# A change to a kernel

A Trainium2 kernel in raw Bass. Each change is traced through the code before it is run; then its result is given, and at the end why.

## The inputs

From the reference program:

~~~python
D_MODEL = 1024
BATCH = 1
SEQ = 256
DEPTH = 2
CHUNK = 64
N_MIXERS = 2
N_SSD_LAYERS = (DEPTH + 1) // 2
N_ATTN_LAYERS = DEPTH // 2
EPS = 1e-6
SSD_EXPAND = 2
SSD_D_INNER = SSD_EXPAND * D_MODEL
SSD_HEAD_DIM = 64
SSD_HEADS = SSD_D_INNER // SSD_HEAD_DIM
SSD_GROUPS = 4
SSD_HEADS_PER_GROUP = SSD_HEADS // SSD_GROUPS
SSD_STATE = 128
SSD_CONV = 4
SSD_CONV_CH = SSD_D_INNER + 2 * SSD_GROUPS * SSD_STATE
SSD_IN = SSD_D_INNER + SSD_CONV_CH + SSD_HEADS
ATTN_HEADS = 8
ATTN_HEAD_DIM = D_MODEL // ATTN_HEADS // 2
ATTN_V_DIM = 2 * ATTN_HEAD_DIM
ATTN_IN = 3 * D_MODEL
ROPE_THETA = 500000.0
ROPE_DIM = ATTN_HEAD_DIM // 4
Q_BLOCK = 128
D_FF = 2816
FFN_CONV = 3
HEAD_DIM = 64
MOBA_HEADS = D_MODEL // (2 * HEAD_DIM)
NSA_HEADS = D_MODEL // (2 * HEAD_DIM)
NSA_KV_GROUPS = 2
NSA_HPG = NSA_HEADS // NSA_KV_GROUPS
MOBA_BLOCK = 256
MOBA_TOPK = 3
CMP_LEN = 32
CMP_STRIDE = 16
SLC_BLOCK = 64
SLC_TOPN = 16
WINDOW = 512
Q_CHUNK = 128
RMS_EPS = 1e-6
NEG = -1e9
def setup_inputs(seed=0):
    out = dict(first_inputs(seed))
    for name, value in second_inputs(seed + 1).items():
        if name != "x":
            out[name + "_2"] = value
    return out
def setup_inputs(seed=0):
    import zlib
    import numpy as np
    out = dict(_drawn_inputs(seed))
    spreads = {}
    factors = {'ssd_conv_b': 3.223,
     'attn_q_norm_g': 3.396,
     'attn_k_norm_g': 3.476,
     'attn_lk1': 3.623,
     'attn_lq2': 2.825,
     'attn_lk2': 5.681,
     'attn_subln_g': 3.458,
     'ffn_conv_b': 4.284,
     'b_ada_2': 3.351,
     'pe_k_2': 25.615,
     'pe_v_2': 3.009}
    for name, (base, spread) in spreads.items():
        noise = np.random.default_rng([zlib.crc32(name.encode()), seed]).standard_normal(out[name].shape)
        drawn = base * np.exp(spread * noise) if base else spread * noise
        out[name] = __import__('jax').numpy.asarray(drawn.astype(out[name].dtype))
    for name, factor in factors.items():
        out[name] = (out[name] * factor).astype(out[name].dtype)
    return out
~~~

## The kernel

This version passes the check below. Parts that the changes do not touch are left out, as marked.

~~~python
from contextlib import ExitStack
import math
import numpy as np
import concourse.bass as bass
from concourse import mybir
F32 = mybir.dt.float32
F32R = mybir.dt.float32r
I32 = mybir.dt.int32
ALU = mybir.AluOpType
ACT = mybir.ActivationFunctionType
AX = mybir.AxisListType
P = 128
S = 256
# ... lines 14 to 17 left out
SSD_INNER, SSD_HEADS, SSD_GROUPS, SSD_P, SSD_N, SSD_TAPS = 2048, 32, 4, 64, 128, 4
XS_TILES = SSD_INNER // P
CONV_TILES = XS_TILES + 2 * SSD_GROUPS
# ... lines 21 to 54 left out
def _const(name, n):
    CONSTS[name] = (CONSTS.get("_n", 0), n)
    CONSTS["_n"] = CONSTS.get("_n", 0) + n
# ... lines 58 to 64 left out
        at, n = CONSTS[name]
# ... lines 66 to 103 left out
GT = XS_TILES // SSD_GROUPS
Z_PAIRS = OUT_PAIRS = XS_TILES // 2
RAW_SLOTS, SPLIT_SLOTS, GU_SLOTS, ADA_SLOTS = 4, 5, 6, 2
LEAD = SPLIT_SLOTS - 1
# ... lines 108 to 110 left out
BC_TILES = 2 * SSD_GROUPS
SCAN_FROM = CONV_TILES - 5
IN_ORDER = (list(range(BC_TILES + GT)) + list(range(CONV_TILES, CONV_TILES + GT)) + list(range(BC_TILES + GT, SCAN_FROM + 1))
            + [CONV_TILES + GT, CONV_TILES + GT + 1] + list(range(SCAN_FROM + 1, CONV_TILES)))
# ... lines 115 to 121 stand in the diff
ATTN_ITEMS = [(what, i) for g in range(KD // 2) for what, i in (("qk", 2 * g), ("qk", 2 * g + 1), ("qk", KD + 2 * g),
                                                               ("qk", KD + 2 * g + 1), ("v", g))]
QK = [i for what, i in ATTN_ITEMS if what == "qk"]
QK_AT = {m: n for n, m in enumerate(QK)}
ATTN_FIRST = 8
ATTN_FILL = {h: [ATTN_FIRST + 2 * h, ATTN_FIRST + 2 * h + 1] for h in range(A_HEADS - 2)}
# ... lines 128 to 137 left out
H_FILL = ((0, "qz", 8), (1, "qz", 9), (2, "qz", 4), (2, "qz", 5), (3, "vm", 0), (4, "qz", 10), (5, "qz", 11),
# ... lines 139 to 144 left out
def weight_chunks():
    plan = [("w_dt", 0, 1, KD * P)]
    plan += [("w_ssd_in", m // 2, 2, KD * P) for m in IN_ORDER[0::2]]
    for _, what, n in CORE_FILL:
        plan.append(("w_ssd_in", CONV_TILES // 2 + n, 2, KD * P) if what == "z" else ("w_ssd_out", n, 2, D))
    plan += [("w_ssd_out", n, 2, D) for n in OUT_REST]
# ... lines 151 to 165 left out
        for what, i in CORE_CHUNKS:
# ... lines 167 to 171 left out
def raw_counts():
    counts, slots = [], [0] * RAW_SLOTS
    for c, (name, _, units, _) in enumerate(CHUNKS):
        slots[c % RAW_SLOTS] += 16 * (2 * units if "outk" in name else 1)
        counts.append(slots[c % RAW_SLOTS])
# ... lines 177 to 179 left out
UNIT_OF = {(CHUNKS[c][0], 2 * CHUNKS[c][1] + part): u for u, (c, part) in enumerate(UNITS)}
# ... lines 181 to 197 left out
OPERAND0 = {"ssd": 0, "ffn0": XS_TILES, "attn": XS_TILES + FF_TILES, "ffn1": XS_TILES + FF_TILES + KD,
            "hyb0": XS_TILES + 2 * FF_TILES + KD, "hyb1": XS_TILES + 2 * FF_TILES + 2 * KD}
OPERAND_UNIT = [UNIT_OF[name, k] for name, n in (
    ("w_ssd_out", XS_TILES), ("w_down0", FF_TILES), ("w_attn_outk", KD), ("w_down1", FF_TILES), ("w_outk0", KD),
    ("w_outk1", KD)) for k in range(n)]
END_OF = {name: n for n, name in enumerate(OPERAND0)}
def other_loads():
    begins = []
    for layer in range(DEPTH):
        up = f"w_up{layer}"
        begins += [((UNIT_OF[up, 0]), ("ada", layer, j)) for j in range(ADA_SLOTS)]
        for m, steps in ADA_AT.items():
            begins += [(UNIT_OF[up, m] + 1, ("ada", layer, s // ADA_TILES + ADA_SLOTS)) for s in steps
# ... lines 211 to 215 left out
    for unit, what in sorted(begins, key=lambda x: x[0]):
# ... lines 217 to 228 left out
def ring_order():
    yield "banks", range(8)
    yield ("sum", N_MIX0), ("rstd", 2 * N_MIX0 + 1)
# ... lines 232 to 236 left out
    for m in IN_ORDER:
        yield ("in", m), ("tap", 3 * (m + 1)) if m < CONV_TILES else ("z", m - CONV_TILES + 1)
# ... lines 239 to 243 left out
                yield ("dec", h), ("exp", 2 * h + 1)
    for h in range(SSD_HEADS):
        g, i = divmod(h, GROUP_HEADS)
        if i == GROUP_HEADS - AHEAD - 1 and g + 1 < SSD_GROUPS:
# ... lines 248 to 262 stand in the diff
    yield "sums", N_FFN0
    def ffn(layer, n):
        for m in range(2 * FF_TILES):
            yield (("up", layer, m), lay_count("ups", layer, m + 1) if m < FIRST_UP else lay_count("ftap", layer, 2 * (m + 1)),
                   m + 1 if 3 <= m < FIRST_UP else None)
            if m == 2:
                yield ("sum", n), ("rstd", 2 * n + 1)
            if DOWN_AT.get(m) == 0:
# ... lines 271 to 274 left out
    for i in range(len(ATTN_ITEMS) + 1):
        if i == 3:
            yield ("sum", N_MIX1), ("rstd", 2 * N_MIX1 + 1)
# ... lines 278 to 293 left out
    for layer in range(DEPTH):
        yield "banks", (2, 3, 6, 7)
        yield ("sum", N_HYB0 + layer), ("rstd", 2 * (N_HYB0 + layer) + 1)
# ... lines 297 to 314 left out
        for _, what, i in H_FILL:
            yield (what, layer, i), lay_count("qz", layer, QZ_COUNT[i]) if what == "qz" else lay_count("vm", layer, i + 1)
def ring_plan():
    plan, last, banks, turn = {}, {}, (), 0
    for key, what, *at in ring_order():
        if key == "banks":
            banks, turn = tuple(what), 0
        elif key == "sums":
            last.update({4 + i: ("res", KD * (what - 1) + 2 * (i + 1)) for i in range(4)})
        elif key == "free":
# ... lines 325 to 334 left out
def build_program(nc, d):
    ctx = ExitStack()
    with ctx:
# ... lines 338 to 340 left out
        def sem(name):
            if name not in sems:
                sems[name] = ctx.enter_context(nc.semaphore("s_" + name))
            return sems[name]
# ... lines 345 to 349 left out
        g_hi, g_lo = sb("g_hi", [P, GU_SLOTS * S], F32R), sb("g_lo", [P, GU_SLOTS * S], F32R)
# ... lines 351 to 355 left out
        small = sb("small", [P, 64])
# ... lines 357 to 363 left out
        bank = [ctx.enter_context(nc.psum_tensor(f"bank{i}", [P, 512], F32)) for i in range(8)]
# ... lines 365 to 368 left out
        def par(name, at=0, n=1, rows=P):
            o = PARAMS[name][0] + at
            return params_sb[0:rows, o:o + n]
        def con(name, at=0, n=None, rows=P):
# ... lines 373 to 377 left out
        class Region:
            def __init__(self, at=0):
                self.at = at
            def get(self, n):
                a = arena[:, self.at:self.at + n]
                self.at += n
                assert self.at <= ARENA, self.at
                return a
            def slots(self, count, n):
                return [self.get(n) for _ in range(count)]
        def diagonal(a):
            return a.rearrange("p (b q) -> p b q", q=P)[:, 0:3:2]
        eps_col = small[:, 0:1]
        ident = con("ident")
        r = Region()
        z_sb, xs_sb = r.get(XS_TILES * S), r.get(XS_TILES * S)
        b_sb, c_sb = r.get(SSD_GROUPS * S), r.get(SSD_GROUPS * S)
        in_acc = r.slots(4, S)
        cb_slot = r.slots(2, 3 * P)
        ms_sb = r.get(S)
        xt_slot = r.slots(2, TT * GT * P)
        tok = r.get(5 * SSD_HEADS)
        head_slot = r.slots(HEAD_SLOTS - 5, 3 * P) + [sq[:, i * 3 * P:(i + 1) * 3 * P] for i in range(5)]
# ... lines 401 to 404 left out
        conv_out = ([tile(b_sb, g) for g in range(SSD_GROUPS)] + [tile(c_sb, g) for g in range(SSD_GROUPS)]
                    + [tile(xs_sb, k) for k in range(XS_TILES)])
        conv_col = [XS_TILES + g for g in range(2 * SSD_GROUPS)] + list(range(XS_TILES))
        r = Region()
        f_up, f_acc, f_gate, f_prod = r.slots(FIRST_UP, S), r.slots(6, S), r.slots(2, S), r.slots(3, S)
        ada_c = r.get(D)
        ada_raw = r.slots(ADA_SLOTS, ADA_TILES * D)
        ada_sums = r.get(ADA_STEPS)
        r = Region()
# ... lines 414 to 420 stand in the diff
        qn_sb, qm_sb, km_sb = r.get(4 * S), r.get(4 * S), r.get(4 * S)
        zs = r.get(8 * S)
        kd_sb = r.get(4 * S).rearrange("p (k g s) -> p k g s", k=2, g=2)
        vm, vsw = r.get(TT * 512), r.get(TT * VSG)
        kc_pair, vc_pair = r.get(H_GROUPS * 2 * CMP_W), r.get(H_HEADS * HD)
        gates = r.get(TT * 24)
        W8 = H_HEADS * CMP_W
        pc, pcT = r.get(TT * W8), r.get(TT * W8)
        st = r.get(TT * 2 * H_HEADS)
        h_scratch = r.at
        slab = [r.get(3 * S), r.get(3 * S)]
        ck, ck2, gel = r.get(2 * CMP_PAIRS * HD), r.get(2 * HD), r.get(2 * 64)
        r = Region(h_scratch)
        b_e, b_p, b_n = r.slots(2, 4 * S), r.slots(2, 4 * S), r.slots(2, 8)
# ... lines 435 to 453 left out
        def norms_before(n):
            return KD * sum(i not in LATE for i in range(n))
        def before_last(count, name):
            return UNIT_OF[name, count - 1] + LEAD - 1
        def sum_count(n, who):
            return sum(len(added(t, who)) for t in NORM_ADDS[0:n + 1])
# ... lines 460 to 486 left out
        def tensor_program():
# ... lines 488 to 490 left out
            def ring(key):
                at, before = RING[key]
                if before is not None:
                    pe.wait_ge(sem(before[0]), before[1])
                return bank[at]
            def accumulators(name):
                for signal, count in RING[name]:
                    pe.wait_ge(sem(signal), count)
            def project(us, outs, made=None, freed=False):
                for k in range(KD):
                    for u, out in zip(us, outs):
                        wh, wl = hi_of(u)[:, k * P:(k + 1) * P], lo_of(u)[:, k * P:(k + 1) * P]
                        if k == 0:
                            pe.wait_ge(sem("whi"), u + 1)
                        if made is not None:
                            pe.wait_ge(sem("hhi"), operands(*made, k))
                        mm(out, wh, tile(h_hi, k), k == 0, False)
                        if made is not None:
                            pe.wait_ge(sem("hlo"), operands(*made, k))
                        mm(out, wh, tile(h_lo, k), False, False)
                        if k == 0:
                            pe.wait_ge(sem("wlo"), u + 1)
                        last = mm(out, wl, tile(h_hi, k), False, k == KD - 1)
                        if k == KD - 1:
                            last.then_inc(sem("unit"), 1)
                        elif freed:
                            last.then_inc(sem("hfree"), 1)
# ... lines 518 to 541 left out
            def out_step(u, g, slot, first, acc=(4, 5, 6, 7)):
                out_wait(u, g)
                for m in range(KD):
                    t = out_product(m, u, slot, first, False, acc)
                t.then_inc(sem("unit"), 1)
# ... lines 547 to 573 left out
            def ssd_projections():
                norm_sum(N_MIX0)
                project([UNIT_OF["w_dt", 0]], [ring("dt")[:, 0:S]], (N_MIX0, True))
                project([UNIT_OF["w_ssd_in", m] for m in IN_ORDER[0:3]], [ring(("in", m))[:, 0:S] for m in IN_ORDER[0:3]])
                for m in IN_ORDER[3:]:
                    project([UNIT_OF["w_ssd_in", m]], [ring(("in", m))[:, 0:S]])
                    if m == 3:
                        b = ring("turn")
# ... lines 582 to 591 left out
            def open_group(g):
                b = ring(("cb", g))
                bg, cg = tile(b_sb, g), tile(c_sb, g)
                pe.wait_ge(sem("silu"), BC_TILES + GT * (g + 1))
                mm(b[:, 0:S], bg[:, 0:P], cg, True, True)
                mm(b[:, S:S + P], bg[:, P:S], cg[:, P:S], False, True).then_inc(sem("cbm"), 1)
                for tt in range(TT):
                    b = ring(("xt", g, tt))
                    for j in range(GT):
                        t = pe.transpose(b[:, j * P:(j + 1) * P], tile(xs_sb, g * GT + j, tt * P, (tt + 1) * P), ident)
                    t.then_inc(sem("xtm"), 1)
            def decays(h):
                b = ring(("dec", h))
# ... lines 605 to 610 left out
            def head_y(h):
                g, i = divmod(h, GROUP_HEADS)
                half, k = h % 2, h // 2
                b = ring(("y", k)) if half == 0 else bank[RING["y", k][0]]
# ... lines 615 to 621 left out
                mm(b[rows, P:S], xt[:, GT * P + c0:GT * P + c0 + SSD_P], mt[:, S:S + P], False,
                   True).then_inc(sem("yh"), 1)
            def group_sum(g):
                b = ring(("gsum", g))[:, 0:S]
                pe.wait_ge(sem("gadd"), (GT - 1) * (g + 1))
                mm(b, ones[:, :], tile(xs_sb, g * GT), True, True).then_inc(sem("gsum"), 1)
            def ssd_scan():
                for h in range(SSD_HEADS):
                    g, i = divmod(h, GROUP_HEADS)
                    if i == GROUP_HEADS - AHEAD - 1 and g + 1 < SSD_GROUPS:
# ... lines 632 to 650 stand in the diff
                        out_step(UNIT_OF["w_ssd_out", k], k, k % GU_SLOTS, k == 0)
                    if n == OUT_REST[0]:
                        group_sum(SSD_GROUPS - 1)
                ks = (XS_TILES - 2, XS_TILES - 1)
                out_finish([UNIT_OF["w_ssd_out", k] for k in ks], ks, [k % GU_SLOTS for k in ks])
            def ffn(layer, n):
# ... lines 657 to 661 left out
                project([up(0), up(1), up(2)], [ring(("up", layer, m))[:, 0:S] for m in range(3)], (n, False))
                norm_sum(n)
                for m in range(3, 2 * FF_TILES):
                    project([up(m)], [ring(("up", layer, m))[:, 0:S]], (n, True) if m == FIRST_UP else None, m == FIRST_UP - 1)
                    if m in DOWN_AT:
                        if DOWN_AT[m] == 0:
                            accumulators(f"ffn{layer}")
                        for i in (2 * DOWN_AT[m], 2 * DOWN_AT[m] + 1):
                            out_step(down(i), g0 + i, (g0 + i) % GU_SLOTS, i == 0)
                last = (FF_TILES - 2, FF_TILES - 1)
                out_finish([down(i) for i in last], [g0 + i for i in last], [(g0 + i) % GU_SLOTS for i in last])
            def attn_items(first, last):
                u0, v0 = UNIT_OF["w_attn_in", 0], UNIT_OF["w_attn_v", 0]
                for i in range(first, last):
                    if i < len(ATTN_ITEMS):
                        what, m = ATTN_ITEMS[i]
                        if i == 0:
                            ms = [m for _, m in ATTN_ITEMS[0:3]]
                            project([UNIT_OF["w_attn_in", m] for m in ms], [ring(("qk", m))[:, 0:S] for m in ms], (N_MIX1, False))
                            norm_sum(N_MIX1)
                        elif what == "qk" and i >= 3:
                            project([UNIT_OF["w_attn_in", m]], [ring(("qk", m))[:, 0:S]])
                        elif what == "v":
                            project_rows(UNIT_OF["w_attn_v", 2 * m], [ring(("v", m, tt))[:, 0:S] for tt in range(TT)], S)
                    heads, turns = trailing(i)
                    for n in heads:
                        b = ring(("heads", n))[:, 0:S]
                        pe.wait_ge(sem("qsq"), n + 1)
                        mm(b, con("block_ones"), qk_sq[n % 6], True, True).then_inc(sem("headm"), 1)
                    for n in turns:
                        b = ring(("rot", n))[:, 0:S]
                        pe.wait_ge(sem("qn"), n + 1)
                        mm(b, con("rope_perm"), tile(q_sb if QK[n] < KD else k_sb, QK[n] % KD), True,
                           True).then_inc(sem("rotm"), 1)
            def attn_core():
# ... lines 697 to 710 left out
                    for n, (qb, kt) in enumerate(((0, 0), (1, 0), (1, 1))):
                        t = pe.transpose(bank[2][:, n * P:(n + 1) * P], a_e[h % 2][:, qb * S + kt * P:qb * S + (kt + 1) * P], ident)
                    t.then_inc(sem("atr"), 1)
                def values(h):
# ... lines 715 to 721 stand in the diff
                def mean_square(h):
                    pe.wait_ge(sem("aosq"), h + 1)
                    mm(bank[3][:, S:2 * S], ones[:, :], o_sq[h % 2], True, True).then_inc(sem("aosum"), 1)
                def out(k):
# ... lines 726 to 729 left out
                    out_step(UNIT_OF["w_attn_outk", k], g, g % GU_SLOTS, k == 0)
                attn_items(0, ATTN_FIRST)
                for h in range(A_HEADS - 2):
                    scores(h)
                    fills = ATTN_FILL[h]
                    attn_items(fills[0], fills[0] + 1)
# ... lines 736 to 739 left out
                    attn_items(fills[1], fills[1] + 1)
# ... lines 741 to 744 left out
                attn_items(len(ATTN_ITEMS), len(ATTN_ITEMS) + 1)
# ... lines 746 to 764 left out
                out_finish([UNIT_OF["w_attn_outk", KD - 1]], [g], [g % GU_SLOTS])
            def hybrid_projections(layer):
                norm_sum(N_HYB0 + layer)
                u0 = UNIT_OF[f"w_kv{layer}", 0]
                project([u0, u0 + 1, u0 + 2], [ring(("kv", layer, m))[:, 0:S] for m in range(3)], (N_HYB0 + layer, True))
                project([u0 + 3], [ring(("kv", layer, 3))[:, 0:S]])
                project_rows(UNIT_OF[f"w_vsg{layer}", 0], [ring(("vsg", layer, tt))[:, 0:VSG] for tt in range(TT)], VSG)
                for i in range(2):
                    b = ring(("cmp", layer, i))
# ... lines 774 to 781 left out
                def q_tiles(ms):
                    for m in ms:
                        project([UNIT_OF[f"w_qz{layer}", m]], [ring(("qz", layer, m))[:, 0:S]])
# ... lines 785 to 807 left out
            def hybrid_core(layer):
# ... lines 809 to 892 left out
                for n in range(HC_UNITS):
                    scores(n)
                    fills = [(what, i) for at, what, i in H_FILL if at == n]
# ... lines 896 to 929 left out
        def scalar_program():
# ... lines 931 to 937 left out
            def ahead(u):
                while at_unit[0] <= min(u, len(UNITS) - 1):
                    v = at_unit[0]
                    c, part = UNITS[v]
                    if part == 0:
                        act.wait_ge(sem(f"raw{c % RAW_SLOTS}"), RAW_COUNT[c])
                    if v >= SPLIT_SLOTS:
                        act.wait_ge(sem("unit"), v - SPLIT_SLOTS + 1)
                    act.activation(hi_of(v), raw_of(v), ACT.Copy).then_inc(sem("whi"), 1)
                    at_unit[0] += 1
# ... lines 948 to 966 left out
            def gu_split(g, full, ready, count):
                act.wait_ge(sem(ready), count)
                if g >= GU_SLOTS:
                    act.wait_ge(sem("unit"), OPERAND_UNIT[g - GU_SLOTS] + 1)
                act.activation(tile(g_hi, g % GU_SLOTS), full, ACT.Copy).then_inc(sem("ghi"), 1)
            def out_split(k):
                gu_split(k, tile(z_sb, k), "nrm", k + 1)
            def ssd_projections():
# ... lines 975 to 983 left out
                for part in range(2):
                    act.activation(sel[part * hT:(part + 1) * hT, :], con("ident", 0, hT, hT), ACT.Copy).then_inc(sem("consts_r"), 1)
# ... lines 986 to 991 left out
                act.activation(small[0:hT, 1:2], par("a_log", rows=hT), ACT.Exp).then_inc(sem("dta"), 1)
# ... lines 993 to 996 left out
                for m in IN_ORDER:
                    u = UNIT_OF["w_ssd_in", m]
                    ahead(u + LEAD)
                    if m == 2:
                        act.wait_ge(sem("dt"), 16)
                        act.activation(acs_hi, acs, ACT.Copy).then_inc(sem("dta"), 1)
                    if m < CONV_TILES:
# ... lines 1004 to 1006 left out
                        act.activation(in_acc[m % 4], bank[RING["in", m][0]][:, 0:S], ACT.Identity,
                                       bias=par("ssd_conv", SSD_TAPS * CONV_TILES + conv_col[m]),
                                       scale=par("ssd_conv", (SSD_TAPS - 1) * CONV_TILES + conv_col[m])
# ... lines 1010 to 1012 left out
                    else:
                        z_tile(m - CONV_TILES)
                    if m == CONV_TILES + GT - 1:
# ... lines 1016 to 1024 left out
                conv_silu(CONV_TILES - 1)
            def z_tile(k):
                m = CONV_TILES + k
                if k == 0:
                    act.wait_ge(sem("dt"), 18)
                act.wait_ge(sem("unit"), UNIT_OF["w_ssd_in", m] + 1)
                act.activation(tile(z_sb, k), bank[RING["in", m][0]][:, 0:S], ACT.Copy).then_inc(sem("z"), 1)
            def open_group(g):
                for tt in range(TT):
# ... lines 1034 to 1036 left out
                    act.activation(xt_slot[g % 2][:, tt * GT * P:(tt + 1) * GT * P], bank[RING["xt", g, tt][0]][:, :],
                                   ACT.Copy).then_inc(sem("xt"), 1)
# ... lines 1039 to 1045 left out
            def silu_group(g):
                table(SILU)
                act.wait_ge(sem("z"), GT * (g + 1))
                zg = z_sb[:, g * GT * S:(g + 1) * GT * S]
# ... lines 1050 to 1053 left out
            def group_norm(g):
                table(LOG_EXP)
                act.wait_ge(sem("gsum"), g + 1)
                if g:
                    act.wait_ge(sem("nrm"), GT * g)
                act.activation(ms_sb, bank[RING["gsum", g][0]][:, 0:S], ACT.Ln, bias=eps_col,
                               scale=1.0 / (GT * P)).then_inc(sem("gms"), 1)
                act.wait_ge(sem("gms"), 2 * g + 1)
                act.activation(ms_sb, ms_sb, ACT.Exp, scale=-0.5).then_inc(sem("gms"), 1)
# ... lines 1063 to 1072 stand in the diff
                        decays(h + AHEAD)
                    if h and h % 2 == 0:
# ... lines 1075 to 1089 stand in the diff
                for n in OUT_REST:
                    if n == OUT_REST[1]:
                        group_norm(SSD_GROUPS - 1)
                    if n + 1 in OUT_REST:
                        out_split(2 * n + 2)
                        out_split(2 * n + 3)
                    for k in (2 * n, 2 * n + 1):
                        ahead(min(UNIT_OF["w_ssd_out", k] + LEAD, before_last(XS_TILES, "w_ssd_out")))
                for m in range(KD):
                    residual_square(N_FFN0, m)
                ahead(UNIT_OF["w_ssd_out", XS_TILES - 1] + LEAD)
# ... lines 1101 to 1153 left out
            def attn_items(first, last):
                for i in range(first, last):
                    if i < len(ATTN_ITEMS):
                        what, m = ATTN_ITEMS[i]
                        if what == "qk":
                            n = QK_AT[m]
                            ahead(UNIT_OF["w_attn_in", m] + LEAD + 1)
                            act.wait_ge(sem("qraw"), n + 1)
                            if n >= 6:
                                act.wait_ge(sem("rot"), 2 * (n - 5))
                            act.activation(qk_sq[n % 6], tile(q_sb if m < KD else k_sb, m % KD), ACT.Square).then_inc(sem("qsq"), 1)
                        else:
                            u = UNIT_OF["w_attn_v", 2 * m + 1]
                            ahead(u + LEAD)
                            act.wait_ge(sem("unit"), u + 1)
                            for tt in range(TT):
                                act.activation(v_sb[:, tt * D + m * S:tt * D + (m + 1) * S], bank[RING["v", m, tt][0]][:, 0:S],
                                               ACT.Identity, bias=0.0, scale=rstd_sb[:, S + tt:S + tt + 1]).then_inc(sem("v"), 1)
                            ahead(u + LEAD + 1)
                    for n in trailing(i)[0]:
                        rs = qk_rs[n % 3]
                        act.wait_ge(sem("headm"), n + 1)
                        if n >= 3:
                            act.wait_ge(sem("qn"), n - 2)
                        act.activation(rs, bank[RING["heads", n][0]][:, 0:S], ACT.Ln, bias=eps_col,
                                       scale=1.0 / HD).then_inc(sem("qrs"), 1)
                        act.wait_ge(sem("qrs"), 2 * n + 1)
                        act.activation(rs, rs, ACT.Exp, scale=-0.5).then_inc(sem("qrs"), 1)
            def attn_core():
# ... lines 1183 to 1188 left out
                def turned_copy(h):
                    act.wait_ge(sem("atr"), h + 1)
                    if h >= 2:
                        act.wait_ge(sem("aval"), h - 1)
                    act.activation(a_p[h % 2], bank[2][:, 0:3 * P], ACT.Copy).then_inc(sem("ap"), 1)
                def square(h):
                    act.wait_ge(sem("aval"), h + 1)
# ... lines 1196 to 1201 stand in the diff
                        act.wait_ge(sem("ao"), h - 1)
                    act.activation(o_rs[h % 2], bank[3][:, S:2 * S], ACT.Ln, bias=eps_col,
                                   scale=1.0 / (2 * HD)).then_inc(sem("aors"), 1)
                    act.wait_ge(sem("aors"), 2 * h + 1)
                    act.activation(o_rs[h % 2], o_rs[h % 2], ACT.Exp, scale=-0.5).then_inc(sem("aors"), 1)
                def out_split(h):
                    gu_split(OPERAND0["attn"] + h, o_out[h % 2], "ao", h + 1)
# ... lines 1209 to 1213 left out
                act.activation(small[:, 6:8], small[:, 4:6], ACT.Exp).then_inc(sem("lam"), 1)
                attn_items(0, ATTN_FIRST)
                for h in range(A_HEADS - 2):
                    fills = ATTN_FILL[h]
                    weights(h)
                    attn_items(fills[0], fills[0] + 1)
                    if h >= 3:
                        out_split(h - 3)
# ... lines 1222 to 1225 left out
                    attn_items(fills[1], fills[1] + 1)
# ... lines 1227 to 1230 left out
                attn_items(len(ATTN_ITEMS), len(ATTN_ITEMS) + 1)
                out_split(h - 3)
# ... lines 1233 to 1238 left out
                out_split(h - 2)
# ... lines 1240 to 1244 left out
                out_split(h - 1)
# ... lines 1246 to 1250 left out
                out_split(h)
                root(h + 1)
                out_split(h + 1)
# ... lines 1254 to 1257 left out
            def hybrid_projections(layer):
                mod = mod_sb[:, layer * 3 * KD:(layer + 1) * 3 * KD]
                norm(N_HYB0 + layer, lambda k: mod[:, k:k + 1])
                for m in range(4):
                    u = UNIT_OF[f"w_kv{layer}", m]
                    ahead(u + LEAD)
                    if m >= 2:
                        act.wait_ge(sem("unit"), u + 1)
                        for g in range(2):
                            for half in range(2):
                                act.activation(kd_sb[half * HD:(half + 1) * HD, m - 2, g, :],
                                               bank[RING["kv", layer, m][0]][g * HD:(g + 1) * HD, 0:S],
                                               ACT.Copy).then_inc(sem("kvA"), 1)
# ... lines 1271 to 1273 left out
                for tt in range(TT):
                    b = bank[RING["vsg", layer, tt][0]]
                    act.activation(vsw[:, tt * VSG:(tt + 1) * VSG], b[:, 0:VSG], ACT.Copy).then_inc(sem("vsg"), 1)
# ... lines 1277 to 1299 left out
            def hybrid_core(layer):
# ... lines 1301 to 1308 left out
                def turned_copy(n):
                    w = turned_width(n)
                    for j in range(2):
# ... lines 1312 to 1314 left out
                        act.activation(b_p[n % 2][:, j * 2 * S:j * 2 * S + w], bank[2 + j][:, 0:w],
                                       ACT.Copy).then_inc(sem("bp"), 1)
                def evict(what, i):
                    if what == "qz":
                        q_evict(layer, i)
                    else:
                        act.wait_ge(sem("unit"), UNIT_OF[f"w_vm{layer}", 2 * i + 1] + 1)
                        act.activation(vm.rearrange("p (t c s) -> p c t s", t=TT, c=2)[:, i],
                                       bank[RING["vm", layer, i][0]][:, :].rearrange("p (t s) -> p t s", t=TT),
                                       ACT.Copy).then_inc(sem("vm"), 1)
# ... lines 1325 to 1332 left out
                for n in range(HC_UNITS):
                    weights(n)
                    fills = [(what, i) for at, what, i in H_FILL if at == n]
# ... lines 1336 to 1382 left out
        def vector_program():
            dve = nc.vector
            at_unit = [0]
            def ahead(u):
                while at_unit[0] <= min(u, len(UNITS) - 1):
                    v = at_unit[0]
                    dve.wait_ge(sem("whi"), v + 1)
                    dve.tensor_tensor(lo_of(v), raw_of(v), hi_of(v).bitcast(F32), ALU.subtract).then_inc(sem("wlo"), 1)
                    at_unit[0] += 1
# ... lines 1392 to 1416 left out
            def out_residual(n, fin, last_unit):
                for m in range(KD):
                    if m == KD - 2:
                        dve.wait_ge(sem("unit"), last_unit + 1)
                    elif m % 2 == 0:
# ... lines 1422 to 1430 left out
            def gu_split(g, full):
                dve.wait_ge(sem("ghi"), g + 1)
                dve.tensor_tensor(tile(g_lo, g % GU_SLOTS), full, tile(g_hi, g % GU_SLOTS).bitcast(F32),
                                  ALU.subtract).then_inc(sem("glo"), 1)
            def out_split(k):
                gu_split(k, tile(z_sb, k))
            def dt_chain():
# ... lines 1438 to 1454 left out
                link(dve.tensor_scalar(dA, dts, small[0:hT, 1:2], -1.0, ALU.mult, ALU.mult))
# ... lines 1456 to 1461 left out
                link(dve.tensor_scalar(stack[:, 2 * S:2 * S + P], acs[:, 0:P], -1.0, acs[:, P - 1:P], ALU.mult, ALU.add))
            def ssd_projections():
                dve.memset(eps_col, EPS).then_inc(sem("eps"), 1)
                dve.memset(ones[:, :], 1.0).then_inc(sem("ones"), 1)
# ... lines 1466 to 1471 stand in the diff
                angles = positions()
                for at, m in enumerate(IN_ORDER):
                    u = UNIT_OF["w_ssd_in", m]
                    ahead(u + LEAD)
# ... lines 1476 to 1480 left out
                    if m < CONV_TILES:
                        b, acc = bank[RING["in", m][0]], in_acc[m % 4]
                        dve.wait_ge(sem("ident"), m + 1)
                        for back in range(1, SSD_TAPS):
                            dve.scalar_tensor_tensor(
                                acc[:, back:S], b[:, 0:S - back],
                                par("ssd_conv", (SSD_TAPS - 1 - back) * CONV_TILES + conv_col[m]), acc[:, back:S],
# ... lines 1488 to 1532 left out
            def group_norm(g):
                dve.wait_ge(sem("gms"), 2 * g + 2)
                for k in range(g * GT, (g + 1) * GT):
                    dve.scalar_tensor_tensor(tile(z_sb, k), tile(z_sb, k), par("ssd_norm_g", k), ms_sb, ALU.mult,
                                             ALU.mult).then_inc(sem("nrm"), 1)
# ... lines 1538 to 1559 stand in the diff
                out_split(2 * OUT_REST[0] + 1)
                for n in OUT_REST:
                    if n == OUT_REST[1]:
                        group_norm(SSD_GROUPS - 1)
                    if n + 1 in OUT_REST:
                        out_split(2 * n + 2)
                        out_split(2 * n + 3)
                    for k in (2 * n, 2 * n + 1):
                        ahead(min(UNIT_OF["w_ssd_out", k] + LEAD, before_last(XS_TILES, "w_ssd_out")))
                out_residual(N_FFN0, 0, UNIT_OF["w_ssd_out", XS_TILES - 1])
                ahead(UNIT_OF["w_ssd_out", XS_TILES - 1] + LEAD)
# ... lines 1571 to 1589 left out
            def ffn(layer, n):
# ... lines 1591 to 1596 left out
                for m in range(2 * FF_TILES + 2):
                    for s in ADA_AT.get(m, ()):
                        ada_step(layer, s)
                    i, is_up = divmod(m, 2)
                    if m < 2 * FF_TILES:
# ... lines 1602 to 1606 left out
                        elif m < FIRST_UP - 4:
                            up_evict(m + 2)
                        elif m == FIRST_UP - 4:
# ... lines 1610 to 1641 left out
            def positions():
# ... lines 1643 to 1674 left out
                for i in range(2):
                    link(dve.tensor_tensor_reduce(pos_f[:, i * HD:(i + 1) * HD], par("lam", 2 * i * HD, HD),
                                                  par("lam", (2 * i + 1) * HD, HD), 1.0, 0.0, ALU.mult, ALU.add,
                                                  small[:, 4 + i:5 + i]))
                dve.tensor_scalar(small[:, 2:3], par("q_g"), 1.0 / math.sqrt(HD), None, ALU.mult).then_inc(sem("trig"), 1)
                dve.tensor_scalar(small[:, 3:4], par("subln_g"), 1.0 - LAMBDA_INIT, None, ALU.mult).then_inc(sem("trig"), 1)
                yield
            def attn_lambda():
                dve.wait_ge(sem("lam"), 1)
                dve.wait_ge(sem("trig"), 15)
                dve.tensor_tensor(small[:, 8:9], small[:, 6:7], small[:, 7:8], ALU.subtract).then_inc(sem("trig"), 1)
                dve.wait_ge(sem("trig"), 16)
                dve.tensor_scalar(small[:, 8:9], small[:, 8:9], LAMBDA_INIT, None, ALU.add).then_inc(sem("trig"), 1)
            def attn_items(first, last):
                for i in range(first, last):
                    if i < len(ATTN_ITEMS):
                        what, m = ATTN_ITEMS[i]
                        if what == "qk":
                            u = UNIT_OF["w_attn_in", m]
                            dve.wait_ge(sem("unit"), u + 1)
                            dve.tensor_tensor(tile(q_sb if m < KD else k_sb, m % KD), bank[RING["qk", m][0]][:, 0:S],
                                              rstd_sb[:, 0:S], ALU.mult).then_inc(sem("qraw"), 1)
                        else:
                            u = UNIT_OF["w_attn_v", 2 * m + 1]
                            ahead(u + LEAD)
                    heads, turns = trailing(i)
                    for n in heads:
                        dst = tile(q_sb if QK[n] < KD else k_sb, QK[n] % KD)
                        dve.wait_ge(sem("qrs"), 2 * n + 2)
                        dve.scalar_tensor_tensor(dst, dst, small[:, 2:3] if QK[n] < KD else par("k_g"), qk_rs[n % 3],
                                                 ALU.mult, ALU.mult).then_inc(sem("qn"), 1)
                    for n in turns:
                        dst, s2 = tile(q_sb if QK[n] < KD else k_sb, QK[n] % KD), qk_sq[n % 6]
                        dve.wait_ge(sem("rotm"), n + 1)
                        if n == 0:
                            dve.wait_ge(sem("sin"), 2)
                        dve.tensor_tensor(s2, bank[RING["rot", n][0]][:, 0:S], sin_sb, ALU.mult).then_inc(sem("rot"), 1)
                        dve.wait_ge(sem("rot"), 2 * n + 1)
                        dve.wait_ge(sem("cosm"), n + 1)
                        dve.tensor_tensor(dst, dst, s2, ALU.add).then_inc(sem("rot"), 1)
                    if i < len(ATTN_ITEMS):
                        ahead(u + LEAD + 1)
            def attn_core():
# ... lines 1718 to 1726 left out
                def scaled(h):
# ... lines 1728 to 1733 left out
                    for qb in range(TT):
                        nk = (qb + 1) * P
                        p0, p1 = (eb[:, (2 * c + qb) * S:(2 * c + qb) * S + nk] for c in range(2))
                        dve.tensor_scalar(p1, p1, rl[:, 2 + qb:3 + qb], small[:, 8:9], ALU.mult, ALU.mult).then_inc(sem("awg"), 1)
                        dve.wait_ge(sem("awg"), 5 * h + 2 + 2 * qb)
                        dve.scalar_tensor_tensor(p0, p0, rl[:, qb:qb + 1], p1, ALU.mult, ALU.subtract).then_inc(sem("awg"), 1)
                def out_full(h):
# ... lines 1741 to 1747 stand in the diff
                def out_ahead(k):
                    ahead(min(UNIT_OF["w_attn_outk", k] + LEAD, before_last(KD, "w_attn_outk")))
                ahead(UNIT_OF["w_attn_in", 0] + LEAD)
                dve.wait_ge(sem("rstd"), 2 * N_MIX1 + 2)
                attn_lambda()
                attn_items(0, ATTN_FIRST)
                for h in range(A_HEADS - 2):
                    fills = ATTN_FILL[h]
# ... lines 1756 to 1766 stand in the diff
                scaled(h)
                out_split(h - 3)
                out_full(h - 2)
                out_ahead(0)
# ... lines 1771 to 1773 left out
                out_split(h - 2)
# ... lines 1775 to 1777 left out
                out_split(h - 1)
# ... lines 1779 to 1781 left out
                out_split(h)
                out_full(h + 1)
                out_split(h + 1)
# ... lines 1785 to 1958 left out
        def gpsimd_program():
# ... lines 1960 to 1966 left out
            def gated(k):
                pool.wait_ge(sem("y"), k + 1)
                pool.wait_ge(sem("zsilu"), k // GT + 1)
                pool.tensor_tensor(tile(z_sb, k), tile(z_sb, k), tile(xs_sb, k), ALU.mult).then_inc(sem("gated"), 1)
            def group_add(k):
                g, j = divmod(k, GT)
                if j:
                    pool.wait_ge(sem("gsq"), k + 1)
                    if j > 1:
                        pool.wait_ge(sem("gadd"), (GT - 1) * g + j - 1)
                    pool.tensor_tensor(tile(xs_sb, k - j), tile(xs_sb, k - j), tile(xs_sb, k), ALU.add).then_inc(sem("gadd"), 1)
# ... lines 1978 to 1987 left out
                for n, m in enumerate(QK):
                    dst = tile(q_sb if m < KD else k_sb, m % KD)
                    pool.wait_ge(sem("rotm"), n + 1)
                    pool.tensor_tensor(dst, dst, cos_sb, ALU.mult).then_inc(sem("cosm"), 1)
            square_adds(N_MIX0)
            for k in range(XS_TILES):
                gated(k)
                if k:
                    group_add(k - 1)
            group_add(XS_TILES - 1)
            square_adds(N_FFN0)
            normed(N_FFN0)
            square_adds(N_MIX1)
            attn_cosines()
            square_adds(N_FFN1)
            normed(N_FFN1)
# ... lines 2004 to 2006 left out
        def sync_program():
# ... lines 2008 to 2024 left out
            def other(what):
                if what[0] == "ada":
# ... lines 2027 to 2029 left out
                    elif j == 0:
# ... lines 2031 to 2033 left out
                elif what[0] == "alibi":
# ... lines 2035 to 2052 left out
            for c in range(1, len(CHUNKS)):
                for what in OTHER_LOADS.get(c, ()):
                    other(what)
                weights(c)
            for what in OTHER_LOADS.get(len(CHUNKS), ()):
# ... lines 2058 to 2093 left out
        at, n = PARAMS[name]
# ... lines 2095 to 2118 left out
    out["w_ssd_in"] = _tiles(np.concatenate([bc, xs, z], 1), 2)
# ... lines 2120 to 2160 left out
~~~

## The check

Each version is built for the chip and then run in the instruction-level simulator with its race detector on. The run must end, and the outputs must be finite and agree with the reference within bounds. A version can fail by a data race, a semaphore race, a deadlock, NaN or inf, wrong values, a read of memory that it has not written, or a refusal by the build. The simulator fills memory that was never written with NaN and refuses most reads of bytes that still belong to an earlier tile.

## Change 1, to the kernel above

~~~diff
--- before.py
+++ after.py
@@ -115,7 +115,13 @@
 ARENA = 16000
 CORE_FILL = [(2, "z", 3), (5, "z", 4), (8, "z", 5), (11, "z", 6), (14, "out", 0), (17, "out", 1), (20, "z", 7),
              (23, "out", 2), (27, "out", 3)]
-GROUP_SUM_AT = {11: 0, 18: 1, 27: 2}
+GROUP_SUM_AT = {11: (0, 1), 17: (1, 1), 27: (2, 0)}
+def core_steps():
+    steps = {at: [(what, 2 * n), (what, 2 * n + 1)] for at, what, n in CORE_FILL}
+    for at, (g, behind) in GROUP_SUM_AT.items():
+        steps[at].insert(behind, ("sum", g))
+    return steps
+CORE_STEPS = core_steps()
 SILU_AT = {5: 1, 14: 2, 23: 3}
 OUT_IN_CORE = sum(what == "out" for _, what, _ in CORE_FILL)
 OUT_REST = list(range(OUT_IN_CORE, OUT_PAIRS))
@@ -248,15 +254,14 @@
             yield from group(g + 1)
         if h + AHEAD < SSD_HEADS:
             yield ("dec", h + AHEAD), ("exp", 2 * (h + AHEAD) + 1)
-        for at, what, n in CORE_FILL:
-            if at == h and what == "z":
-                for k in (2 * n, 2 * n + 1):
-                    yield ("in", CONV_TILES + k), ("z", k + 1)
-            if at == h and (what, n) == ("out", 0):
+        for what, n in CORE_STEPS.get(h, ()):
+            if what == "z":
+                yield ("in", CONV_TILES + n), ("z", n + 1)
+            if (what, n) == ("out", 0):
                 yield "free", "ssd"
                 yield "banks", (0, 1, 2, 3)
-        if h in GROUP_SUM_AT:
-            yield ("gsum", GROUP_SUM_AT[h]), ("gms", 2 * GROUP_SUM_AT[h] + 1)
+            if what == "sum":
+                yield ("gsum", n), ("gms", 2 * n + 1)
         if h % 2 == 0:
             yield ("y", h // 2), ("y", h // 2 + 1)
     yield ("gsum", SSD_GROUPS - 1), ("gms", 2 * SSD_GROUPS - 1)
@@ -414,7 +419,7 @@
         q_sb, k_sb, v_sb = r.get(KD * S), r.get(KD * S), r.get(TT * D)
         qk_sq, qk_rs = r.slots(6, S), r.slots(3, S)
         a_e, a_p, a_n = r.slots(2, 4 * S), r.slots(2, 3 * P), r.slots(2, 8)
-        o_sq, o_rs, o_out = r.slots(2, S), r.slots(2, S), r.slots(2, S)
+        o_sq, o_rs, o_out, o_raw = r.slots(2, S), r.slots(2, S), r.slots(2, S), r.slots(2, S)
         cos_sb, sin_sb, pos_f, ang, kk_f = (alibi[:, i * S:(i + 1) * S] for i in range(5))
         pos_i = alibi[:, 5 * S:6 * S].bitcast(I32)
         r = Region()
@@ -632,19 +637,16 @@
                         open_group(g + 1)
                     if h + AHEAD < SSD_HEADS:
                         decays(h + AHEAD)
-                    for at, what, n in CORE_FILL:
-                        if at != h:
-                            continue
-                        for k in (2 * n, 2 * n + 1):
-                            if what == "z":
-                                m = CONV_TILES + k
-                                project([UNIT_OF["w_ssd_in", m]], [ring(("in", m))[:, 0:S]])
-                            else:
-                                if k == 0:
-                                    accumulators("ssd")
-                                out_step(UNIT_OF["w_ssd_out", k], k, k % GU_SLOTS, k == 0)
-                    if h in GROUP_SUM_AT:
-                        group_sum(GROUP_SUM_AT[h])
+                    for what, k in CORE_STEPS.get(h, ()):
+                        if what == "z":
+                            m = CONV_TILES + k
+                            project([UNIT_OF["w_ssd_in", m]], [ring(("in", m))[:, 0:S]])
+                        elif what == "out":
+                            if k == 0:
+                                accumulators("ssd")
+                            out_step(UNIT_OF["w_ssd_out", k], k, k % GU_SLOTS, k == 0)
+                        else:
+                            group_sum(k)
                     head_y(h)
                 for n in OUT_REST[:-1]:
                     for k in (2 * n, 2 * n + 1):
@@ -715,7 +717,7 @@
                     pe.wait_ge(sem("ap"), h + 1)
                     pe.wait_ge(sem("v"), TT * (h // 2 + 1))
                     if h:
-                        pe.wait_ge(sem("ao"), h)
+                        pe.wait_ge(sem("araw"), h)
                     mm(bank[3][:, 0:S], v_sb[:, h * P:(h + 1) * P], a_p[h % 2][:, 0:S], True, False)
                     mm(bank[3][:, P:S], v_sb[:, D + h * P:D + (h + 1) * P], a_p[h % 2][:, S:S + P], False,
                        True).then_inc(sem("aval"), 1)
@@ -1063,10 +1065,9 @@
             def ssd_scan():
                 for h in range(SSD_HEADS):
                     g, i = divmod(h, GROUP_HEADS)
-                    for at, what, n in CORE_FILL:
-                        if at == h + 1 and what == "out":
-                            out_split(2 * n)
-                            out_split(2 * n + 1)
+                    for what, k in CORE_STEPS.get(h + 2, ()):
+                        if what == "out":
+                            out_split(k)
                     if i == GROUP_HEADS - AHEAD - 1 and g + 1 < SSD_GROUPS:
                         open_group(g + 1)
                     if h + AHEAD < SSD_HEADS:
@@ -1075,15 +1076,14 @@
                         square(h // 2 - 1)
                     if h in SILU_AT:
                         silu_group(SILU_AT[h])
-                    if h - 1 in GROUP_SUM_AT:
-                        group_norm(GROUP_SUM_AT[h - 1])
-                    for at, what, n in CORE_FILL:
-                        if at == h:
-                            for k in (2 * n, 2 * n + 1):
-                                u = UNIT_OF["w_ssd_in", CONV_TILES + k] if what == "z" else UNIT_OF["w_ssd_out", k]
-                                ahead(u + LEAD)
-                                if what == "z":
-                                    z_tile(k)
+                    for what, k in CORE_STEPS.get(h, ()):
+                        if what == "z":
+                            ahead(UNIT_OF["w_ssd_in", CONV_TILES + k] + LEAD)
+                            z_tile(k)
+                        elif what == "out":
+                            ahead(UNIT_OF["w_ssd_out", k] + LEAD)
+                        else:
+                            group_norm(k)
                 out_split(2 * OUT_REST[0])
                 out_split(2 * OUT_REST[0] + 1)
                 square(XS_TILES - 1)
@@ -1196,6 +1196,9 @@
                     if h >= 2:
                         act.wait_ge(sem("aosum"), h - 1)
                     act.activation(o_sq[h % 2], bank[3][:, 0:S], ACT.Square).then_inc(sem("aosq"), 1)
+                    if h >= 2:
+                        act.wait_ge(sem("ao"), h - 1)
+                    act.activation(o_raw[h % 2], bank[3][:, 0:S], ACT.Copy).then_inc(sem("araw"), 1)
                 def root(h):
                     act.wait_ge(sem("aosum"), h + 1)
                     if h >= 2:
@@ -1466,6 +1469,7 @@
                 for m in range(KD):
                     square_add(N_MIX0, m)
                 dve.wait_ge(sem("params"), 16)
+                ahead(0)
                 norm(N_MIX0, lambda k: par("mix_g", k))
                 ahead(LEAD)
                 dt_chain()
@@ -1538,22 +1542,22 @@
             def ssd_scan():
                 for h in range(SSD_HEADS):
                     g, i = divmod(h, GROUP_HEADS)
-                    for at, what, n in CORE_FILL:
-                        if at == h + 1 and what == "out":
-                            out_split(2 * n)
-                            out_split(2 * n + 1)
+                    for what, k in CORE_STEPS.get(h + 2, ()):
+                        if what == "out":
+                            out_split(k)
                     if i == GROUP_HEADS - AHEAD - 1 and g + 1 < SSD_GROUPS:
                         open_group(g + 1)
                     if h + AHEAD < SSD_HEADS:
                         differences(h + AHEAD)
                     if h + AHEAD - 1 < SSD_HEADS:
                         times_cb(h + AHEAD - 1)
-                    if h - 1 in GROUP_SUM_AT:
-                        group_norm(GROUP_SUM_AT[h - 1])
-                    for at, what, n in CORE_FILL:
-                        if at == h:
-                            for k in (2 * n, 2 * n + 1):
-                                ahead((UNIT_OF["w_ssd_in", CONV_TILES + k] if what == "z" else UNIT_OF["w_ssd_out", k]) + LEAD)
+                    for what, k in CORE_STEPS.get(h, ()):
+                        if what == "z":
+                            ahead(UNIT_OF["w_ssd_in", CONV_TILES + k] + LEAD)
+                        elif what == "out":
+                            ahead(UNIT_OF["w_ssd_out", k] + LEAD)
+                        else:
+                            group_norm(k)
                     if h % 2:
                         pair_y(h // 2)
                 out_split(2 * OUT_REST[0])
@@ -1741,7 +1745,8 @@
                     dve.wait_ge(sem("aors"), 2 * h + 2)
                     if h >= 2:
                         dve.wait_ge(sem("glo"), OPERAND0["attn"] + h - 1)
-                    dve.scalar_tensor_tensor(o_out[h % 2], bank[3][:, 0:S], small[:, 3:4], o_rs[h % 2],
+                    dve.wait_ge(sem("araw"), h + 1)
+                    dve.scalar_tensor_tensor(o_out[h % 2], o_raw[h % 2], small[:, 3:4], o_rs[h % 2],
                                              ALU.mult, ALU.mult).then_inc(sem("ao"), 1)
                 def out_split(h):
                     gu_split(OPERAND0["attn"] + h, o_out[h % 2])
@@ -1756,11 +1761,11 @@
                     maxima(h)
                     attn_items(fills[0], fills[0] + 1)
                     scaled(h)
+                    attn_items(fills[1], fills[1] + 1)
                     if h >= 3:
                         out_split(h - 3)
                     if h >= 2:
                         out_full(h - 2)
-                    attn_items(fills[1], fills[1] + 1)
                 h = A_HEADS - 2
                 maxima(h)
                 attn_items(len(ATTN_ITEMS), len(ATTN_ITEMS) + 1)
~~~

### Trace

1. The hunks, in the diff's order.
 - Constants: `GROUP_SUM_AT` becomes `{11: (0, 1), 17: (1, 1), 27: (2, 0)}`, and `CORE_STEPS` holds single tiles with a ("sum", g) inserted. Group 1's sum moves from 18 to 17.
 - `ring_order`: walks `CORE_STEPS`, so bank turns follow the new order.
 - Arena: adds `o_raw`, two slots of S columns.
 - PE `ssd_scan`: z, out and sum are now interleaved before `head_y(h)`.
 - PE `values`: waits `araw` >= h instead of `ao` >= h.
 - ACT `ssd_scan`: `out_split` comes two heads early, and `group_norm` runs in the head of its sum (before: one head later).
 - ACT `square` (attention): adds a Copy of bank 3 to `o_raw` and a semaphore `araw`.
 - DVE `ssd_projections`: `ahead(0)` before `norm`.
 - DVE `ssd_scan`: as on ACT; `group_norm` now stands before the `pair_y` of the head of its sum.
 - DVE `out_full`: waits `araw`, reads `o_raw`.
 - DVE `attn_core`: `attn_items(fills[1], ...)` moves ahead of `out_split` and `out_full`.

2. The step table by hand, from `CORE_FILL`: h=2: z6,z7; 5: z8,z9; 8: z10,z11; 11: z12,sum0,z13; 14: out0,out1; 17: out2,sum1,out3; 20: z14,z15; 23: out4,out5; 27: sum2,out6,out7. Every key of `GROUP_SUM_AT` (11, 17, 27) exists in `steps`, so there is no KeyError. Ring and PE walk the same table, with decays before it and y after it. The bank order agrees.

3. Are the early splits in order behind their norms? `out_split(k)` on ACT waits `nrm` >= k+1. At h=12 it handles out0 and out1, needing `nrm` 2; the DVE `group_norm(0)` runs at h=11 and gives 4. At h=15, out2 and out3 need 4, which is present. At h=21, out4 and out5 need 6, from `group_norm(1)` at h=17. At h=25, out6 and out7 need 8. Slot reuse starts at g=6: `unit` of out0, which PE issues at h=14. These close.

4. Group 0's sum at PE h=11. `group_sum(0)` waits `gadd` >= (GT-1)*1 = 3, with GT = 16/4 = 4. Pool increments `gadd` for j = 1, 2, 3, so the third comes from `group_add(3)`. Pool runs `gated(k)` and then `group_add(k - 1)`, so `group_add(3)` stands behind `gated(4)`. That waits `y` >= 5, the pair of heads 8 and 9, whose `pair_y(4)` is at DVE h=9. PE has issued `head_y(9)` before h=11. `gsq` >= 4 comes from ACT `square(3)` at h=8. `zsilu` >= 2 comes from `silu_group(1)` at h=5, which needs `z` 8, and z7 is made at h=2. Group 0 clears with one head to spare.

5. Group 2's sum at PE h=27. `gadd` >= 9 needs `group_add(11)`, behind `gated(12)`, which waits `y` >= 13: heads 24 and 25, before h=27. `zsilu` 4 comes from `silu_group(3)` at h=23 with `z` 16 from z15 at h=20. `gsq` 12 comes from `square(11)` at h=24. This one clears as well.

6. Group 1's sum, moved to h=17. `group_sum(1)` waits `pe.wait_ge(sem("gadd"), (GT - 1) * (g + 1))`, which is 6. Increments 4, 5 and 6 come from `group_add(5)`, `(6)` and `(7)`. `gsq` >= 8 for the last is met by ACT `square(7)` at h=16. Is Pool able to reach `group_add(7)`? Its loop issues `gated(8)` first, and `gated(8)` waits `y` >= 9. That count is the ninth pair, heads 16 and 17.

7. Who gives `y` 9? DVE calls `if h % 2: pair_y(h // 2)`, so `pair_y(8)` is at h=17. One increment per pair is the count used by both `gated` (k+1) and the ring entry `("y", h // 2 + 1)`. PE issues `head_y(17)` only after the steps of h=17, so after `group_sum(1)`, which is blocked on `gadd` 6. The product of head 17 is never issued. The body of `pair_y` is left out, so its own wait on `yh` cannot be quoted.

8. Does the cycle depend on that unseen wait? On DVE at h=17 the new loop runs `group_norm(1)` before `pair_y(8)`. It starts with `dve.wait_ge(sem("gms"), 2 * g + 2)`, value 4. ACT increments `gms` past 2 for g=1 only after `act.wait_ge(sem("gsum"), g + 1)`, value 2, which only `group_sum(1)` gives. So DVE waits on ACT, ACT on PE, PE on Pool's `gadd` 6, Pool on `y` 9, and `y` 9 on DVE's later `pair_y(8)`. The ring closes with printed lines. In the version before, PE summed at h=18, after `head_y(17)`, and DVE normed at h=19, after `pair_y(8)`.

9. Could Pool pass the waiting `gated(8)`? Its wait is in the same program stream, and the Trainium skill's page "TensorE: Matmul & The Clock Gate" gives the GPSIMD queue as strict FIFO per Q7. `group_add(7)` cannot start first. No other printed line increments `gadd`.

10. Arena space: 2048*3 + 6*256 + 3*256 + 2*1024 + 2*384 + 16 + 8*256 = 13328 columns, against `ARENA` 16000. `o_raw` fits, and it is F32 in SBUF. `o_raw[h % 2]` reuse waits `ao` >= h-1, which covers the reader of h-2. The DVE read waits `araw` >= h+1.

11. Bank 3: `values(h)` used to wait `ao` >= h, which implied `root(h-1)` had read `bank[3][:, S:2 * S]`. Now `araw` >= h leaves the Ln of `root(h-1)` possibly unordered with the matmul into the same bank. "PSUM — Partial Sum Buffer" in the Trainium skill counts disjoint columns of one bank × quadrant as a collision. The schedule lines are partly left out, so this stays a possible race, in a later phase.

12. The new `ahead(0)` on DVE waits `whi` >= 1. ACT's place for its first split is in left-out lines, so nothing is concluded.

13. Ranking: the cycle at h=17 holds on every schedule and lies in the first layer, before the attention code with the possible bank 3 clash. The forecast is that PE, ACT, DVE and Pool stop there waiting on each other.

Verdict before the run: it deadlocks (chance of passing: 3 in 100).

### Result

The version deadlocked.

~~~text
DeadlockException: Deadlock detected!
simulate(): machine quiescent with 15 timeline(s) still parked — deadlock:
  Core 0: ACT waits for PE, PE waits for PL, PL waits for DVE, DVE waits for ACT.
  Core 0: ACT is stuck at I-10451 (EventSemaphore, just before kernel.py:1061): s_gsum (Sem149) is 1 and must be >= 2. PE I-1779 (Matmult, kernel.py:495) would add 1, but PE is stuck at it; 2 more instructions would add to it.
  Core 0: PE is stuck at I-1779 (Matmult, kernel.py:495): s_gadd (Sem148) is 5 and must be >= 6. PL I-15835 (TensorTensor, kernel.py:1982) would add 1, but comes 3 instructions after I-15831, where PL is stuck; 6 more instructions would add to it.
  Core 0: PL is stuck at I-15831 (EventSemaphore, just before kernel.py:1975): s_
~~~

## Trying a fix

Steps 6 to 8 found it: PE's `s_gadd` 5 of 6 is `group_sum(1)`, ACT's `s_gsum` 1 of 2 `group_norm(1)`; PL's line is cut. The sum must follow `pair_y(8)`, so step 18, whose key the table lacks; the other two sums already do.

~~~diff
--- before.py
+++ after.py
@@ -116,9 +116,9 @@
 CORE_FILL = [(2, "z", 3), (5, "z", 4), (8, "z", 5), (11, "z", 6), (14, "out", 0), (17, "out", 1), (20, "z", 7),
              (23, "out", 2), (27, "out", 3)]
-GROUP_SUM_AT = {11: (0, 1), 17: (1, 1), 27: (2, 0)}
+GROUP_SUM_AT = {11: (0, 1), 18: (1, 0), 27: (2, 0)}
 def core_steps():
     steps = {at: [(what, 2 * n), (what, 2 * n + 1)] for at, what, n in CORE_FILL}
     for at, (g, behind) in GROUP_SUM_AT.items():
-        steps[at].insert(behind, ("sum", g))
+        steps.setdefault(at, []).insert(behind, ("sum", g))
     return steps
 CORE_STEPS = core_steps()
~~~

At step 18 PE has issued `head_y(17)` and DVE has passed `pair_y(8)`, so Pool can reach `group_add(7)`. The ring order there is again that of the passing kernel, and `nrm` 8 still precedes the splits at 21. The remaining risk is in attention: bank 3's weaker `araw` wait now gets exercised, in partly hidden code. Disjoint columns make a reported race less likely, so passing is favoured. Chance of passing: 80 in 100.

The patched version failed with a data race.

~~~text
PsumBankConflict: PSUM bank conflict (core 0): PE WRITE(bank3) and the earlier Activation READ(bank3) both use PSUM bank 3, partitions 0-31, and nothing orders them: the earlier instruction is Activation instruction #525 and engine PE is only synchronized with Activation instructions through #524. Two engines may not access one 2048-byte PSUM bank within the same 32-partition quadrant at the same time, reads included and whether or not their bytes overlap (here partitions 0-127 on Activation and 0-127 on PE): the bank is one single-ported RAM per partition and the hardware does not arbitrate. On trn2 the NEFF runs to completion and NRT reports TRAINIUM_NC_ERROR_TYPE_PSUM_COLLISION (NRT_EXEC_COMPLETED_WITH_ERR, code 1004), a colliding read can return corrupted data and a colliding Activation or DVE write is mostly dropped; measured for every pairing of a PE write, an Activation read or write and a DVE read or write in one block, clean across quadrants and across banks. Order the two with a semaphore wait, or put them on different banks. (neuron-cc's scheduler fences such pairs, in a p
~~~

### A second try, on top of the first

The first fault is gone: the run now reaches attention, where a fault hidden by the deadlock shows. PE's write to bank 3 knows Activation only through #524; the unordered read is #525. The message is cut later. Likely these are `square`'s Square, counted by `aosq`, and the added Copy to `o_raw`, counted by `araw`: `mean_square(h)` waits only `aosq` h+1, so its matmul into columns S:2 * S can overlap the Copy. It must wait `araw` h+1 too. Step 11 named a possible slip of the same kind in `values(h)`: `ao` >= h implied the Ln of `root(h-1)`, while `araw` >= h by itself does not. That Ln brings `aors` to 2(h-1)+1 = 2h-1, the count to wait for. Both waits keep `values` free of `ao` >= h, so `o_raw` keeps its purpose.

~~~diff
--- before.py
+++ after.py
@@ -719,4 +719,5 @@
                     if h:
                         pe.wait_ge(sem("araw"), h)
+                        pe.wait_ge(sem("aors"), 2 * h - 1)
                     mm(bank[3][:, 0:S], v_sb[:, h * P:(h + 1) * P], a_p[h % 2][:, 0:S], True, False)
                     mm(bank[3][:, P:S], v_sb[:, D + h * P:D + (h + 1) * P], a_p[h % 2][:, S:S + P], False,
@@ -724,4 +725,5 @@
                 def mean_square(h):
                     pe.wait_ge(sem("aosq"), h + 1)
+                    pe.wait_ge(sem("araw"), h + 1)
                     mm(bank[3][:, S:2 * S], ones[:, :], o_sq[h % 2], True, True).then_inc(sem("aosum"), 1)
                 def out(k):
~~~

Every ACT read of bank 3 now precedes the next PE write there: Square and Copy before `mean_square`, Ln before the next `values`. The new risk is a cycle. The old `ao` >= h already implied `aors` 2h, and Copy of head h needs only `ao` h-1, so both waits ask less of DVE than the old one. DVE's reordered loop and the hidden tail remain uncertain, but passing is likely. Chance of passing: 85 in 100.

The patched version passed the check.

The run bears out the sum's move, and that the reported conflict lay between PE's writes and ACT's reads of bank 3 in attention, though not on a chip. The two new waits were not tested apart. That the reported pair is the Copy and `mean_square(h)` is likely and not shown, since the printed part of the message names no line; the need of the `aors` wait rests on left-out schedule lines. Two statements were false: "the other two sums already do" (sum 0 at 11 precedes `pair_y(8)`; the pair that it needs is `pair_y(4)`, which it follows), and "Disjoint columns make a reported race less likely" (the check counts whole banks).

## Why change 1 failed

The first rule comes from the code: in-order streams around a semaphore cycle. With Pool's loop as it stands, PE has to sum group 1 after `head_y(17)`, and DVE has to norm it after `pair_y(8)`. A chip would hang too, since the waits are real; not run there.

The second rule is the bank rule of PSUM: two engines may not use one bank and quadrant at once, reads included, so another engine's next write has to be ordered after the last read. Before the change, `aosq` counted the only printed ACT read between `values(h)` and `mean_square(h)`, and `ao` >= h ordered the later reads before the next `values`. The added Copy stands behind the counted Square, on columns that `mean_square` does not write, and that does not make it safe.

The trace in hindsight. The forecast of a deadlock was right, and steps 6 to 8 decided it. Step 7 left the wait inside `pair_y` open because its body is left out; step 8 closed the ring without it, and the first message confirms that ring.

Step 11 looked at the right bank and rule, but at `values(h)` and the Ln of `root(h-1)`. The first try's run reported a conflict that fits the new Copy and `mean_square(h)`, a pair that neither step 10 nor step 11 examined. Whether the Ln needed a wait of its own stays open: the schedule lines are partly left out, and `values(h)` also waits for `ap` h+1 from ACT. Step 12's `ahead(0)` rested on left-out lines; the same line stands in the patched version, which passed.

To carry over. When a consumer step is moved earlier in a software-pipelined loop, recount its last producer in the other engine's program order, including any unrelated wait placed in front of it. Then check whether that wait needs work that now comes after the moved step. When a read of a PSUM bank is added behind a read that a semaphore counts, find each other engine's next access to that bank and quadrant and see that it is ordered after the new read, by a wait of its own or by one that already covers it.
